# Two-part transformer with several attention kinds, MLP and gated feed-forward layers

A Trainium2 kernel in raw Bass, and a series of changes to it. Each change is traced through the code, then its result is given.

Weight chunks stream by DMA into two `W_raw` slots; the Scalar engine copies each into `W_hi`, and the Vector engine subtracts to get the remainder `W_lo`. The Tensor engine forms the weight products by matmuls on these halves into `PS`, three per term in `natural_chunk` and `down_chunk`, and the Vector and Scalar engines carry the sums into `T0`, `T1`, `T2`, `X` or regions of the shared buffer `U`. Norm stages square and scale `X` or `MEM`, transpose the result, and split it into the two halves of `XN`. Every engine walks the same list of stages in its own stream, with loops inside a stage. Explicit semaphores order them: for example `chunk_done` for finished chunks, `acc_read` for drained sums, `h_done` for hidden results and `x_new` for the residual.

## The inputs

The reference program's inputs, by name, type and shape:

~~~text
x: float32 [1, 256, 1024]
norm_mix: float32 [2, 1024]
norm_mlp: float32 [2, 1024]
norm_final: float32 [1024]
ev_w_in: float32 [1, 1024, 1952]
ev_rpb: float32 [1, 8, 15, 31]
ev_q_norm: float32 [1, 256]
ev_w_uq: float32 [1, 256, 768]
ev_kv_norm: float32 [1, 128]
ev_w_ukv: float32 [1, 128, 1024]
ev_w_o: float32 [1, 1024, 1024]
od_w_in: float32 [1, 1024, 9216]
od_w_o: float32 [1, 1024, 1024]
mlp_w1: float32 [2, 1024, 4096]
mlp_w2: float32 [2, 4096, 1024]
mem_2: float32 [1, 256, 1024]
ffn_norm_2: float32 [2, 2, 1024]
ffn_w_gate_up_2: float32 [2, 2, 1024, 5632]
ffn_w_down_2: float32 [2, 2, 2816, 1024]
mix_norm_2: float32 [2, 1024]
mem_norm_2: float32 [1024]
mem_w_kv_2: float32 [2, 1024, 1024]
a_w_in_2: float32 [1, 1024, 3584]
a_conv_w_2: float32 [1, 3, 1024]
a_w_out_2: float32 [1, 1536, 1024]
kv_norm_2: float32 [1024]
w_kvf_2: float32 [1024, 2056]
b_f_2: float32 [8]
b_w_q_2: float32 [1, 1024, 1536]
b_w_out_2: float32 [1, 1536, 1024]
final_norm_2: float32 [1024]
~~~

## The kernel

This version passes the check below. Parts that the changes do not touch are left out, as marked.

~~~python
from contextlib import ExitStack
import numpy as np
import concourse.bass as bass
from concourse import mybir
F32 = mybir.dt.float32
F32R = mybir.dt.float32r
ALU = mybir.AluOpType
ACT = mybir.ActivationFunctionType
AXIS = mybir.AxisListType
P = 128
S = 256
TT = S // P
D = 1024
KD = D // P
CH = 2048
TCOLS = CH // KD
EPS = 1e-6
NEG = -1e30
NA_H, NA_W = 8, 512
DIL_G, DIL_H = 3, 16
FF1, FF2 = 4096, 2816
ROWS, GRID = 4, 64
SLOTS = 6
CONST = {}
# ... lines 25 to 30 left out
NCONST = _at
GAINS = {}
# ... lines 33 to 39 left out
NGAIN = _at
class Count:
    def __init__(self, sem):
        self.sem, self.n, self.dyn = sem, 0, 0
    def inc(self, ins):
        self.n += 1
        ins.then_inc(self.sem, 1)
    def value(self):
        return self.dyn + self.n
def repeat(engine, n, body, counts=(), straight=False):
    if straight or n < 2:
        for i in range(n):
            body(i)
        return
    with engine.Fori(0, n) as i:
        start = [c.n for c, _ in counts]
        for c, per in counts:
            c.dyn = i * per
        body(i)
        for (c, per), was in zip(counts, start):
            assert c.n - was == per, (c.n, was, per)
            c.dyn, c.n = 0, was + per * n
class Plan:
    def __init__(self):
        self.stages, self.g, self.u, self.down = [], 0, 0, 0
    def add(self, kind, name, chunks=0, uses=0, **more):
        st = dict(kind=kind, name=name, g=self.g, u=self.u, n=chunks, down=self.down, **more)
        self.g += chunks
        self.u += uses
        self.down += kind == "down"
        self.stages.append(st)
        return st
def make_plan(w):
    p = Plan()
    def norm(gain, src="x"):
        p.add("norm", "norm_" + gain, gain=GAINS[gain], src=src)
    def up(name, weight, col, chunks, **more):
        p.add("up", name, chunks, chunks, w=weight, col=col, **more)
    def natural(name, weight, col, blocks, ncols=512, **more):
        p.add("natural", name, 2 * blocks, blocks, w=weight, col=col, blocks=blocks,
              ncols=ncols, **more)
    def down(name, weight, rows, scale=1.0, ncols=D, ks=2, after="x", src="h", **more):
        p.add("down", name, rows // (ks * P), 0, w=weight, scale=scale, ncols=ncols, ks=ks,
              after=after, src=src, **more)
# ... lines 84 to 134 left out
def build_program(nc, a, out):
# ... lines 136 to 152 left out
    with ctx:
        def sb(name, shape, dt=F32):
            return ctx.enter_context(nc.sbuf_tensor(name, shape, dt))
        def sem(name):
            return ctx.enter_context(nc.semaphore(name))
# ... lines 158 to 160 left out
        XN = sb("XN", [P, KD, 2, S], F32R)
        SX = sb("SX", [P, 2, 2, 2 * S], F32R)
        X = sb("X", [P, TT, D])
        K = sb("K", [P, NCONST])
        G = sb("G", [P, NGAIN])
        GF = sb("GF", [P, D])
# ... lines 167 to 170 left out
        ST = sb("ST", [P, 64])
        U = sb("U", [P, 25088])
        PS = ctx.enter_context(nc.psum_tensor("PS", [P, 8, 512], F32))
        const = lambda name: K[:, CONST[name][0]:CONST[name][1]]
        ident = const("ident")
        def region(at, n):
            return U[:, at:at + n]
        H0 = 0
        XS = region(0, 2 * D).rearrange("p (t n) -> p t n", t=TT)
        R = dict(na_qk=2048, na_v=4096, mla_qn=5120, mla_kn=6656, latent=8192, lat_s=9024,
                 c=9792, mla_v=10560, mla_qT=11584, mla_kT=13632, na_bias=15680,
                 sm=18752, pt=21824)
        DIL0, DIL_SIZE = 2048, 6144
        RD = dict(sm=DIL0 + DIL_G * DIL_SIZE, pt=DIL0 + DIL_G * DIL_SIZE + 3072)
# ... lines 185 to 187 left out
        RB = dict(mem=18944, mem_k0=7680, mem_k1=8704, mem_v0=9728, mem_v1=10752, fox_k=11776,
                  fox_v=13824, fox_q=15872, mem_q=17920, ck=18944, sm=20992, pt=24064)
        MEM = region(RB["mem"], 2 * D).rearrange("p (t n) -> p t n", t=TT)
# ... lines 191 to 196 left out
        gain_in = sem("gain_in")
        x_in, mem_in = sem("x_in"), sem("mem_in")
        raw_full = [sem("raw_full0"), sem("raw_full1")]
        w_hi = sem("w_hi")
        w_lo = sem("w_lo")
        chunk_done = sem("chunk_done")
        acc_read = sem("acc_read")
        cross_out = sem("cross_out")
        h_done = sem("h_done")
        st_hi, st_lo = sem("st_hi"), sem("st_lo")
        x_new = sem("x_new")
        n_sq = sem("n_sq")
        n_rstd = sem("n_rstd")
        n_scaled = sem("n_scaled")
        n_tr = sem("n_tr")
        n_hi = sem("n_hi")
        n_lo = sem("n_lo")
        silu_out = sem("silu_out")
        rope_in, rope_sum = sem("rope_in"), sem("rope_sum")
        rope_tr, rope_kept = sem("rope_tr"), sem("rope_kept")
        mla_a, mla_p, mla_t, mla_r = sem("mla_a"), sem("mla_p"), sem("mla_t"), sem("mla_r")
        f_v, f_a, f_t = sem("f_v"), sem("f_a"), sem("f_t")
        s_score, s_soft, s_exp, s_norm = sem("s_score"), sem("s_soft"), sem("s_exp"), sem("s_norm")
        s_pt, s_pte, s_pv = sem("s_pt"), sem("s_pte"), sem("s_pv")
        bias_in, bias_ready = sem("bias_in"), sem("bias_ready")
        dve_chain, act_chain, pool_chain = sem("dve_chain"), sem("act_chain"), sem("pool_chain")
        out_done = sem("out_done")
        def head(what, h):
            if what == "na":
                pb = 64 * (h % 2)
                q = region(R["na_qk"] + (h // 2) * S, S)[pb:pb + 64, :]
                k = region(R["na_qk"] + (4 + h // 2) * S, S)[pb:pb + 64, :]
                v = lambda g, kt: region(R["na_v"] + kt * 512 + h * 64, 64)
                y = region(H0 + (h // 2) * S, S)[pb:pb + 64, :]
                return dict(G=1, q=[q], k=[k], v=v, y=y, pb=pb, scale=64 ** -0.5, bias="na", R=R, h=h)
            if what == "mla":
                pb = 64 * (h % 2)
                q = region(R["mla_qT"] + h * S, S)[0:96, :]
                k = region(R["mla_kT"] + h * S, S)[0:96, :]
                v = lambda g, kt: region(R["mla_v"] + kt * 512 + h * 64, 64)
                y = region(H0 + (4 + h // 2) * S, S)[pb:pb + 64, :]
                return dict(G=1, q=[q], k=[k], v=v, y=y, pb=pb, scale=96 ** -0.5, bias=None, R=R, h=h)
            if what == "dil":
                pb, blk, pair = 64 * (h % 2), h // 8, h // 2
                q = [region(DIL0 + g * DIL_SIZE + pair * S, S)[pb:pb + 64, :] for g in range(3)]
                k = [region(DIL0 + g * DIL_SIZE + 2048 + pair * S, S)[pb:pb + 64, :] for g in range(3)]
                v = lambda g, kt: region(DIL0 + g * DIL_SIZE + 4096 + blk * 1024 + kt * 512
                                         + (h % 8) * 64, 64)
                y = region(H0 + pair * S, S)[pb:pb + 64, :]
                return dict(G=3, q=q, k=k, v=v, y=y, pb=pb, scale=64 ** -0.5, bias="dil", R=RD, h=h)
            if what == "fox":
                q = region(RB["fox_q"] + h * S, S)
                k = region(RB["fox_k"] + h * S, S)
                v = lambda g, kt: region(RB["fox_v"] + (h // 4) * 1024 + kt * 512 + (h % 4) * P, P)
                y = region(H0 + h * S, S)
                return dict(G=1, q=[q], k=[k], v=v, y=y, pb=0, scale=P ** -0.5, bias="fox", R=RB, h=h)
            l = int(what[3])
            q = region(RB["mem_q"] + h * S, S)
            k = region(RB[f"mem_k{l}"] + h * S, S)
            v = lambda g, kt: region(RB[f"mem_v{l}"] + kt * 512 + h * P, P)
            y = region(H0 + (8 + h) * S, S)
            return dict(G=1, q=[q], k=[k], v=v, y=y, pb=0, scale=P ** -0.5, bias=None, R=RB, h=h)
        heads, n_groups = [], 0
        h_count = 0
        n_norm = n_final = 0
        for st in stages:
            st["h0"] = h_count
            if st["kind"] == "attend":
                st["a0"] = len(heads)
# ... lines 266 to 335 left out
        def e_out_done(n):
            for st in stages:
                if st["kind"] == "attend" and st["a0"] <= n < st["a0"] + len(st["what"]):
                    return st["h0"] + n - st["a0"] + 1
        def raw_count(g, slot):
            if isinstance(g, int):
                return 16 * (g // 2 + 1)
            return g * 8 + (16 if slot == 0 else 8)
        def down_src(st, j):
            if st["src"] == "c":
                at = R["c"] + (0 if st["name"] == "uq" else 2 * S)
                return region(at, st["ks"] * S)
            return U[:, bass.ds(H0 + j * 2 * S, 2 * S)]
        def operands_ready(eng, st):
            eng.wait_ge(acc_read, st["u"])
            if st["name"] == "even":
                eng.wait_ge(mla_a, 2)
                eng.wait_ge(mla_p, 3)
            if st["name"] == "dilated":
                eng.wait_ge(rope_kept, 4 * DIL_G)
            if st["name"] == "fox":
                eng.wait_ge(dve_chain, 1)
# ... lines 358 to 362 left out
            def load(g, slot, src, ks, n):
                if not isinstance(g, int) or g >= 2:
                    sp.wait_ge(w_lo, 2 * (g - 1))
                dst = W_raw[:, slot, 0:ks * n].rearrange("p (k n) -> p k n", k=ks)
                sp.dma_start(dst, src).then_inc(raw_full[slot], 16)
# ... lines 368 to 372 left out
                    def body(i):
                        for s in range(2):
                            load(g0 + 2 * i + s, slots[s],
                                 w_[:, :, bass.ds(st["col"] + (2 * i + s) * TCOLS, TCOLS)], KD, TCOLS)
                    repeat(sp, n // 2, body, straight=g0 == 0)
                elif kind == "glu":
                    def body(i):
                        for s in range(2):
                            load(g0 + 2 * i + s, slots[s],
                                 w_[:, :, bass.ds(s * FF2 + i * TCOLS, TCOLS)], KD, TCOLS)
# ... lines 383 to 390 left out
                    def body(i):
                        for c in range(2):
                            load(g0 + 2 * i + c, slots[c],
                                 w_[:, 4 * c:4 * c + 4, bass.ds(i * 512, 512)], 4, 512)
# ... lines 395 to 405 left out
                    def body(i):
                        for s in range(2):
                            load(g0 + 2 * i + s, slots[s],
                                 w_[:, bass.ds((2 * i + s) * ks, ks), :], ks, st["ncols"])
# ... lines 410 to 417 left out
        def _(pe):
            mm, tr = nc.tensor.matmul, nc.tensor.transpose
            def chunk_ready(g):
                pe.wait_ge(w_lo, 2 * g + 2)
            def acc_free(u):
                if not isinstance(u, int) or u >= 2:
                    pe.wait_ge(acc_read, u - 1)
            def wT(tile, slot, k, fb):
                return tile[:, slot, k * TCOLS + fb * P:k * TCOLS + (fb + 1) * P]
# ... lines 427 to 443 left out
            def three(bank, xh, xl, wh, wl, start, stop):
                mm(bank, xh, wh, start=start, stop=False)
                mm(bank, xh, wl, start=False, stop=False)
                return mm(bank, xl, wh, start=False, stop=stop)
            def natural_chunk(g, slot, pair, c, ncols):
                chunk_ready(g)
                for t in range(TT):
                    for ks in range(4):
                        k, n = 4 * c + ks, slice(ks * ncols, (ks + 1) * ncols)
                        last = three(PS[:, 2 * pair + t, 0:ncols],
                                     XN[:, k, 0, t * P:(t + 1) * P], XN[:, k, 1, t * P:(t + 1) * P],
                                     W_hi[:, slot, n], W_lo[:, slot, n], k == 0, k == KD - 1)
                last.then_inc(chunk_done, 1)
            def down_chunk(st, g, staged, slot, first, final):
                chunk_ready(g)
                pe.wait_ge(st_lo, staged)
                ncols, ks_n = st["ncols"], st["ks"]
                for t in range(TT):
                    for ks in range(ks_n):
                        x = slice(ks * S + t * P, ks * S + (t + 1) * P)
                        for b in range(2):
                            lo, hi = b * 512, min(ncols, b * 512 + 512)
                            n = slice(ks * ncols + lo, ks * ncols + hi)
                            last = three(PS[:, 4 + 2 * t + b, 0:hi - lo],
                                         SX[:, slot, 0, x], SX[:, slot, 1, x],
                                         W_hi[:, slot, n], W_lo[:, slot, n],
                                         first and ks == 0, final and ks == ks_n - 1)
                last.then_inc(chunk_done, 1)
            staged = 0
            pe.wait_ge(consts_in, 32)
            for st in stages:
                g0, u0, n, kind = st["g"], st["u"], st["n"], st["kind"]
                slots, pairs = (g0 % 2, (g0 + 1) % 2), (u0 % 2, (u0 + 1) % 2)
                if kind == "norm":
                    i = st["i"]
                    if u0:
                        pe.wait_ge(acc_read, u0)
                    pe.wait_ge(n_scaled, 2 * i_norm(st) + 2)
                    for b in range(4):
                        for k in (2 * b, 2 * b + 1):
                            for t in range(TT):
                                at = (k % 2) * S + t * P
                                last = tr(PS[:, b, at:at + P], XS[:, t, k * P:(k + 1) * P], ident)
                        last.then_inc(n_tr, 1)
                    pe.wait_ge(n_lo, 4 * st["k"] + 4)
                elif kind in ("up", "glu"):
                    def body(i):
                        for s in range(2):
                            up_chunk(g0 + 2 * i + s, u0 + 2 * i + s, slots[s], pairs[s])
                    repeat(pe, n // 2, body, straight=g0 == 0)
                elif kind == "conv":
                    for c in range(n):
                        up_chunk(g0 + c, u0 + c, (g0 + c) % 2, (u0 + c) % 2)
                elif kind == "natural":
                    for b in range(st["blocks"]):
                        acc_free(u0 + b)
                        for c in range(2):
                            natural_chunk(g0 + 2 * b + c, slots[c], (u0 + b) % 2, c, st["ncols"])
                elif kind == "dilated_in":
                    def turn(i, b, q):
                        pe.wait_ge(rope_sum, 4 * i + b + 1)
                        if q >= 2:
                            pe.wait_ge(rope_kept, 4 * i + b - 1)
                        elif not isinstance(i, int):
                            pass
                        for pr in range(4):
                            for t in range(TT):
                                last = tr(PS[:, 4 + 2 * (b % 2) + pr // 2,
                                             (pr % 2) * S + t * P:(pr % 2) * S + (t + 1) * P],
# ... lines 513 to 515 left out
                    def body(i):
                        for b in range(6):
                            acc_free(u0 + 6 * i + b)
                            for c in range(2):
                                natural_chunk(g0 + 12 * i + 2 * b + c, slots[c], (u0 + b) % 2, c, 512)
                            if 1 <= b <= 4:
                                turn(i, b - 1, b - 1)
                    repeat(pe, DIL_G, body)
                elif kind == "forget":
                    chunk_ready(g0)
# ... lines 526 to 532 left out
                    last.then_inc(chunk_done, 1)
                    pe.wait_ge(f_v, 2)
                    tri, ls = const("tri"), T1[:, 80:96]
                    for q in range(TT):
# ... lines 537 to 545 left out
                elif kind == "down":
                    for j in (0,) if n > 1 else ():
                        down_chunk(st, g0, staged + 1, g0 % 2, True, False)
                    if n == 1:
                        if st["name"] == "ukv":
                            pe.wait_ge(x_new, st["x0"])
                        down_chunk(st, g0, staged + 1, g0 % 2, True, True)
                    mid = max(n - 2, 0)
                    def body(i):
                        for s in range(2):
                            down_chunk(st, g0 + 1 + 2 * i + s, staged + 2 + 2 * i + s,
                                       (g0 + 1 + s) % 2, False, False)
# ... lines 558 to 561 left out
                elif kind == "mla_in":
                    pe.wait_ge(acc_read, u0)
                    pe.wait_ge(mla_p, 1)
                    lat = region(R["lat_s"], 768)
                    for b in range(3):
# ... lines 567 to 570 left out
                elif kind == "mla_qk":
                    pe.wait_ge(mla_p, 2)
                    for src, bank in ((R["mla_qn"], 4), (R["mla_kn"], 0)):
                        for h in range(8):
# ... lines 575 to 579 left out
                elif kind == "attend":
                    a0, m = st["a0"], len(st["what"])
                    def scores(n):
# ... lines 583 to 585 left out
                        for prev in e["score_prev"]:
                            if heads[prev]["bias"]:
                                pe.wait_ge(s_soft, prev + 1)
                            else:
                                pe.wait_ge(s_exp, 2 * prev + 2)
                        for t in range(TT):
                            for g in range(e["G"]):
# ... lines 593 to 596 left out
                    def values(n):
                        e = heads[n]
                        pe.wait_ge(s_norm, n + 1)
                        for g in range(e["G"]):
                            if e["pt_prev"][g]:
                                pe.wait_ge(s_pte, e["pt_prev"][g])
                            for kt in range(TT):
                                for t in range(TT):
# ... lines 605 to 609 left out
                        if n >= 2:
                            pe.wait_ge(h_done, e_out_done(n - 2))
                        d = 64 if e["pb"] or e["bias"] in ("na", "dil") or e["scale"] == 96 ** -0.5 else P
                        o = PS[e["pb"]:e["pb"] + d, 6 + n % 2, 0:S]
                        for g in range(e["G"]):
                            pe.wait_ge(s_pte, e["group0"] + g + 1)
                            for kt in range(TT):
                                last = mm(o, e["v"](g, kt), e["ptile"][g][:, kt * S:(kt + 1) * S],
# ... lines 618 to 626 left out
        def _(act):
            A = nc.scalar.activation
            def split_hi(g, slot):
                if not isinstance(g, int) or g >= 2:
                    act.wait_ge(chunk_done, g - 1)
                act.wait_ge(raw_full[slot], raw_count(g, slot))
                for h in range(2):
                    A(W_hi[:, slot, halves(slot, h)], W_raw[:, slot, halves(slot, h)],
                      ACT.Copy).then_inc(w_hi, 1)
            def ahead(g, slot):
                if not isinstance(g, int) or g + 1 < G_TOTAL:
                    split_hi(g + 1, 1 - slot)
            def cross(g, u, pair):
                act.wait_ge(chunk_done, g + 1)
                if not isinstance(u, int) or u >= 2:
                    act.wait_ge(acc_read, u - 1)
                A(T0[:, pair, :].rearrange("p (f t) -> p f t", f=2),
                  PS[:, 2 * pair:2 * pair + 2, S:2 * S], ACT.Copy).then_inc(cross_out, 1)
            def stage_hi(st, j, g, slot):
                if st["src"] == "c":
                    act.wait_ge(h_done, st["h0"])
                elif st["each"]:
                    act.wait_ge(h_done, st["h0"] - n_made(st) + j + 1)
                else:
                    act.wait_ge(h_done, st["h0"])
                act.wait_ge(chunk_done, g - 1)
                A(SX[:, slot, 0, 0:st["ks"] * S], down_src(st, j), ACT.Copy).then_inc(st_hi, 1)
            split_hi(0, 0)
            for st in stages:
                g0, u0, n, kind = st["g"], st["u"], st["n"], st["kind"]
                slots, pairs = (g0 % 2, (g0 + 1) % 2), (u0 % 2, (u0 + 1) % 2)
                if kind in ("norm", "final"):
                    i = i_norm(st)
                    src = MEM if st.get("src") == "mem" else X
                    if st.get("src") == "mem":
                        act.wait_ge(mem_in, 16)
                        act.wait_ge(x_new, st["x0"])
                    elif st["x0"] == 0:
                        act.wait_ge(x_in, 16)
                    for t in range(TT):
                        if st.get("src") != "mem" and st["x0"]:
                            act.wait_ge(x_new, st["x0"] - 1 + t)
                        if i:
                            act.wait_ge(n_scaled, 2 * i)
                        A(XS[:, t, :], src[:, t, :], ACT.Square,
                          accum_out=ST[:, t:t + 1]).then_inc(n_sq, 1)
                    if kind == "norm":
                        for b in range(4):
                            act.wait_ge(n_tr, 4 * st["k"] + b + 1)
                            if b == 0:
                                act.wait_ge(chunk_done, g0) if g0 else None
                            for k in (2 * b, 2 * b + 1):
                                last = A(XN[:, k, 0, :], PS[:, b, (k % 2) * S:(k % 2 + 1) * S],
                                         ACT.Copy, scale=G[:, st["gain"] + k:st["gain"] + k + 1])
                            last.then_inc(n_hi, 1)
                elif kind in ("up", "conv", "natural"):
                    def body(i):
                        for s in range(2):
                            ahead(g0 + 2 * i + s, slots[s])
                            if kind != "natural":
                                cross(g0 + 2 * i + s, u0 + 2 * i + s, pairs[s])
                    repeat(act, n // 2, body, straight=g0 == 0)
                elif kind == "glu":
                    def body(i):
                        for s in range(2):
                            ahead(g0 + 2 * i + s, slots[s])
                            cross(g0 + 2 * i + s, u0 + 2 * i + s, pairs[s])
                            if s == 0:
                                act.wait_ge(acc_read, u_of(st) + 2 * i + 1)
                                act.wait_ge(h_done, st["h0"] + i)
                                A(T3[:], T1[:], ACT.Silu).then_inc(silu_out, 1)
                    repeat(act, n // 2, body)
                elif kind == "dilated_in":
                    def keep(i, b):
                        act.wait_ge(rope_tr, 4 * i + b + 1)
                        at = i * DIL_SIZE + (DIL0 + (b // 2) * 2048 + (b % 2) * 1024)
                        A(U[:, bass.ds(at, 1024)],
                          PS[:, 4 + 2 * (b % 2):6 + 2 * (b % 2), :].rearrange("p b n -> p (b n)"),
                          ACT.Copy).then_inc(rope_kept, 1)
                    def body(i):
                        for b in range(6):
                            for c in range(2):
                                ahead(g0 + 12 * i + 2 * b + c, slots[c])
                            if b >= 2:
                                keep(i, b - 2)
                    repeat(act, DIL_G, body)
                elif kind == "down":
                    def body(i):
                        for s in range(2):
                            stage_hi(st, 2 * i + s, g0 + 2 * i + s, slots[s])
                            ahead(g0 + 2 * i + s, slots[s])
                    repeat(act, n // 2, body)
                    if n % 2:
                        stage_hi(st, n - 1, g0 + n - 1, (g0 + n - 1) % 2)
                        ahead(g0 + n - 1, (g0 + n - 1) % 2)
                elif kind == "forget":
                    ahead(g0, slots[0])
                    act.wait_ge(f_v, 1)
                    A(T1[:, 32:48], T1[:, 16:32], ACT.Exp, scale=-1.0).then_inc(f_a, 1)
                    act.wait_ge(f_a, 1)
                    A(T1[:, 48:64], T1[:, 32:48], ACT.Ln, bias=1.0).then_inc(f_a, 1)
                elif kind == "mla_in":
                    act.wait_ge(acc_read, u_of(st))
                    lat = region(R["latent"], 832)
                    for t in range(TT):
# ... lines 732 to 736 left out
                elif kind == "mla_qk":
                    act.wait_ge(mla_t, 2)
                    A(region(R["mla_qT"], 2048)[0:96, :],
                      PS[0:96, 4:8, :].rearrange("p b n -> p (b n)"), ACT.Copy).then_inc(mla_a, 1)
                elif kind == "attend":
                    a0, m = st["a0"], len(st["what"])
                    def exps(n):
                        e = heads[n]
                        act.wait_ge(s_soft, n + 1)
                        w_ = e["G"] * S
                        for t in range(TT):
                            src = e["probs"] if e["bias"] else e["scores"]
                            A(e["probs"][:, t * w_:(t + 1) * w_], src[:, t * w_:(t + 1) * w_], ACT.Exp,
                              bias=e["mx"][:, t:t + 1], scale=1.0 if e["bias"] else e["scale"],
                              accum_out=e["z"][:, t:t + 1]).then_inc(s_exp, 1)
                    def keep_pt(n):
                        e = heads[n]
                        for g in range(e["G"]):
                            act.wait_ge(s_pt, e["group0"] + g + 1)
                            if n:
                                act.wait_ge(s_pv, n - 1 if e["G"] == 1 and n > 1 else n)
                            A(e["ptile"][g], PS[:, e["pt_banks"][g], :], ACT.Copy).then_inc(s_pte, 1)
                    exps(a0)
# ... lines 760 to 764 left out
        def _(dve):
            V = nc.vector
            chain = Count(dve_chain)
            def link(ins):
                chain.inc(ins)
                dve.wait_ge(dve_chain, chain.value())
            def split_lo(g, slot):
                for h in range(2):
                    dve.wait_ge(w_hi, 2 * g + h + 1)
                    V.tensor_tensor(W_lo[:, slot, halves(slot, h)], W_raw[:, slot, halves(slot, h)],
                                    W_hi[:, slot, halves(slot, h)], ALU.subtract).then_inc(w_lo, 1)
            def ahead(g, slot):
                if not isinstance(g, int) or g + 1 < G_TOTAL:
                    split_lo(g + 1, 1 - slot)
            def add_halves(st, dst, u, pair):
                dve.wait_ge(cross_out, u - u_of(st) + cross0(st) + 1)
                return V.tensor_tensor(dst.rearrange("p (f t) -> p f t", f=2),
                                       PS[:, 2 * pair:2 * pair + 2, 0:S],
                                       T0[:, pair, :].rearrange("p (f t) -> p f t", f=2), ALU.add)
# ... lines 784 to 786 left out
            for st in stages:
                g0, u0, n, kind = st["g"], st["u"], st["n"], st["kind"]
                slots, pairs = (g0 % 2, (g0 + 1) % 2), (u0 % 2, (u0 + 1) % 2)
                if kind in ("norm", "final"):
                    i = i_norm(st)
                    src = MEM if st.get("src") == "mem" else X
                    if kind == "final":
# ... lines 794 to 800 left out
                            V.tensor_tensor(X[:, t, :], XS[:, t, :], GF[:], ALU.mult).then_inc(x_new, 1)
                        else:
                            V.tensor_scalar(XS[:, t, :], src[:, t, :], ST[:, t:t + 1], None,
                                            ALU.mult).then_inc(n_scaled, 1)
                    if kind == "norm":
                        for b in range(4):
                            dve.wait_ge(n_hi, 4 * st["k"] + b + 1)
                            for k in (2 * b, 2 * b + 1):
                                last = V.scalar_tensor_tensor(
                                    XN[:, k, 1, :], PS[:, b, (k % 2) * S:(k % 2 + 1) * S],
                                    G[:, st["gain"] + k:st["gain"] + k + 1], XN[:, k, 0, :],
                                    ALU.mult, ALU.subtract)
                            last.then_inc(n_lo, 1)
                elif kind == "up":
                    at = dest_at[st["dest"]]
                    def body(i):
                        for s in range(2):
                            g, c = g0 + 2 * i + s, 2 * i + s
                            ahead(g, slots[s])
                            dve.wait_ge(chunk_done, g + 1)
                            dst = U[:, bass.ds(at + c * 512, 512)]
                            if st["post"] == "copy":
                                add_halves(st, dst, u0 + c, pairs[s]).then_inc(acc_read, 1)
                            else:
                                dve.wait_ge(h_done, st["h0"] + c)
                                add_halves(st, T1[:], u0 + c, pairs[s]).then_inc(acc_read, 1)
                                dve.wait_ge(acc_read, u0 + c + 1)
                                V.scalar_tensor_tensor(dst, T1[:], 0.0, T1[:], ALU.max,
                                                       ALU.mult).then_inc(h_done, 1)
                    repeat(dve, n // 2, body, straight=g0 == 0)
                elif kind == "glu":
                    def body(i):
                        ahead(g0 + 2 * i, slots[0])
                        dve.wait_ge(chunk_done, g0 + 2 * i + 1)
                        dve.wait_ge(h_done, st["h0"] + i)
                        add_halves(st, T1[:], u0 + 2 * i, pairs[0]).then_inc(acc_read, 1)
                        ahead(g0 + 2 * i + 1, slots[1])
                        dve.wait_ge(chunk_done, g0 + 2 * i + 2)
                        add_halves(st, T2[:], u0 + 2 * i + 1, pairs[1]).then_inc(acc_read, 1)
                        dve.wait_ge(acc_read, u0 + 2 * i + 2)
                        dve.wait_ge(silu_out, silu0(st) + i + 1)
                        V.tensor_tensor(U[:, bass.ds(H0 + i * 512, 512)], T3[:], T2[:],
                                        ALU.mult).then_inc(h_done, 1)
                    repeat(dve, n // 2, body)
                elif kind == "natural":
                    ncols = st["ncols"]
                    for b in range(st["blocks"]):
                        for c in range(2):
                            ahead(g0 + 2 * b + c, slots[c])
                        dve.wait_ge(chunk_done, g0 + 2 * b + 2)
                        p = (u0 + b) % 2
                        at = dest_at[st["dest"]] + b * 1024
                        V.tensor_copy(region(at, 2 * ncols).rearrange("p (t n) -> p t n", t=2),
                                      PS[:, 2 * p:2 * p + 2, 0:ncols]).then_inc(acc_read, 1)
                elif kind == "dilated_in":
                    cosd, sind = const("cosd"), const("sind")
                    def wide(table, t, lo, hi):
                        return table[:, t * 64 + lo:t * 64 + hi].unsqueeze(1).to_broadcast([P, 8, hi - lo])
                    def body(i):
                        for b in range(6):
                            for c in range(2):
                                ahead(g0 + 12 * i + 2 * b + c, slots[c])
                            dve.wait_ge(chunk_done, g0 + 12 * i + 2 * b + 2)
                            p = (u0 + b) % 2
                            if b >= 4:
                                at = i * DIL_SIZE + (DIL0 + 4096 + (b - 4) * 1024)
                                V.tensor_copy(U[:, bass.ds(at, 1024)],
                                              PS[:, 2 * p:2 * p + 2, :].rearrange("p b n -> p (b n)")
                                              ).then_inc(acc_read, 1)
                                continue
                            if b:
                                dve.wait_ge(rope_sum, 4 * i + b)
                            for t in range(TT):
                                x = PS[:, 2 * p + t, :].rearrange("p (h d) -> p h d", h=8)
                                m1 = rope_m1[:, t * 512:(t + 1) * 512].rearrange("p (h d) -> p h d", h=8)
                                m2 = rope_m2[:, t * 512:(t + 1) * 512].rearrange("p (h d) -> p h d", h=8)
                                V.tensor_tensor(m1, x, wide(cosd, t, 0, 64), ALU.mult)
                                V.tensor_tensor(m2[:, :, 0:32], x[:, :, 32:64],
                                                wide(sind, t, 0, 32), ALU.mult)
                                last = V.tensor_tensor(m2[:, :, 32:64], x[:, :, 0:32],
                                                       wide(sind, t, 32, 64), ALU.mult)
                            last.then_inc(acc_read, 1)
                    repeat(dve, DIL_G, body)
                elif kind == "conv":
                    cu2 = conv_cu[:, :, 2:S + 2]
                    link(V.memset(conv_cu[:, :, 0:2], 0.0))
                    for c in range(4):
# ... lines 888 to 905 left out
                        V.tensor_tensor(region(H0 + c * 512, 512), conv_acc.rearrange("p f t -> p (f t)"),
                                        conv_b, ALU.mult).then_inc(h_done, 1)
                        dve.wait_ge(h_done, st["h0"] + c + 1)
                elif kind == "down":
                    def body(i):
                        for s in range(2):
                            ahead(g0 + 2 * i + s, slots[s])
# ... lines 913 to 942 left out
                elif kind == "mla_in":
# ... lines 944 to 967 left out
                    for b in range(3):
                        col = GAINS["q_norm"] + b if b < 2 else GAINS["ckv_norm"]
                        V.tensor_scalar(region(R["c"] + b * S, S), PS[:, b // 2, (b % 2) * S:(b % 2 + 1) * S],
                                        G[:, col:col + 1], None, ALU.mult).then_inc(h_done, 1)
                elif kind == "mla_qk":
                    dve.wait_ge(mla_t, 3)
# ... lines 974 to 993 left out
                elif kind == "attend":
                    a0, m = st["a0"], len(st["what"])
                    def soft(n):
# ... lines 997 to 1012 left out
                        elif e["bias"] == "na":
                            if n == a0:
                                dve.wait_ge(bias_ready, 1)
                            for t in range(TT):
                                at = R["na_bias"] + e["h"] * SLOTS * GRID + (2 - 2 * t) * GRID
                                last = V.scalar_tensor_tensor(pr[:, t, :], sc[:, t, :], e["scale"],
                                                              region(at, S), ALU.mult, ALU.add)
# ... lines 1020 to 1041 left out
                        last.then_inc(s_norm, 1)
                    def output(n):
                        e = heads[n]
                        dve.wait_ge(s_pv, n + 1)
                        d = e["y"].shape[0]
                        V.tensor_copy(e["y"], PS[e["pb"]:e["pb"] + d, 6 + n % 2, 0:S]).then_inc(h_done, 1)
                    soft(a0)
                    for n_ in range(a0, a0 + m):
                        if n_ + 1 < a0 + m:
                            soft(n_ + 1)
                        normalise(n_)
                        if n_ > a0:
                            output(n_ - 1)
                    output(a0 + m - 1)
        @block.gpsimd
        def _(pool):
            chain = Count(pool_chain)
            chain.inc(nc.gpsimd.memset(ST[:, 62:64], -0.5))
            pool.dma_start(K[:], a["const"]).then_inc(consts_in, 16)
            pool.dma_start(G[:], a["gains"]).then_inc(consts_in, 16)
            gains = (a["norm_final"], a["final_norm_2"])
            wide = lambda v: v.rearrange("(o n) -> o n", o=1).to_broadcast([P, D])
            pool.dma_start(GF[:], wide(gains[0])).then_inc(gain_in, 16)
            bias = region(R["na_bias"], NA_H * SLOTS * GRID)
            pool.dma_start(bias, a["na_bias"]).then_inc(bias_in, 16)
            pool.wait_ge(bias_in, 16)
            pool.wait_ge(consts_in, 32)
            rows = NA_H * SLOTS
            view = bias.rearrange("p (r n) -> p r n", r=rows)
            nc.gpsimd.tensor_tensor(view, view, const("window").unsqueeze(1).to_broadcast([P, rows, GRID]),
                                    ALU.add).then_inc(bias_ready, 1)
            def rstd(cols, width, done):
                chain.inc(nc.gpsimd.tensor_scalar(cols, cols, 1.0 / width, EPS, ALU.mult, ALU.add))
                pool.wait_ge(pool_chain, chain.value())
                nc.gpsimd.tensor_tensor(cols, cols, ST[:, 62:62 + cols.shape[1]], ALU.pow).then_inc(done, 1)
            for st in stages:
                g0, n, kind = st["g"], st["n"], st["kind"]
                if kind in ("norm", "final"):
                    for t in range(TT):
                        pool.wait_ge(n_sq, 2 * i_norm(st) + t + 1)
                        rstd(ST[:, t:t + 1], D, n_rstd)
                if kind == "mla_in":
                    pool.wait_ge(mla_a, 1)
                    rstd(ST[:, 4:6], 256, mla_r)
                    rstd(ST[:, 6:8], 128, mla_r)
                if kind == "down":
                    def body(i, js=(0, 1)):
                        for s in js:
                            j, slot = 2 * i + s, (g0 + s) % 2
                            pool.wait_ge(st_hi, staged0(st) + j + 1)
                            nc.gpsimd.tensor_tensor(SX[:, slot, 1, 0:st["ks"] * S], down_src(st, j),
                                                    SX[:, slot, 0, 0:st["ks"] * S],
                                                    ALU.subtract).then_inc(st_lo, 1)
                    repeat(pool, n // 2, body)
                    if n % 2:
                        body(n // 2, (0,))
                    if st["name"] == "od_o":
                        pool.wait_ge(x_new, st["x0"] + 2)
                        pool.dma_start(MEM, a["mem_2"][0].rearrange("(t p) n -> p t n", p=P)
                                       ).then_inc(mem_in, 16)
                elif kind == "dilated_in":
                    def body(i):
                        for b in range(4):
                            pool.wait_ge(acc_read, u_of(st) + 6 * i + b + 1)
                            if b >= 2:
                                pool.wait_ge(rope_tr, 4 * i + b - 1)
                            nc.gpsimd.tensor_tensor(rope_out[:, b % 2, :], rope_m1, rope_m2,
                                                    ALU.add).then_inc(rope_sum, 1)
                    repeat(pool, DIL_G, body)
                elif kind == "final" and not st["out"]:
                    pool.wait_ge(x_new, st["x0"] + 2)
                    pool.dma_start(GF[:], wide(gains[1])).then_inc(gain_in, 16)
def _constants():
    p, k = np.arange(P), np.arange(S)
    tokens = np.arange(S).reshape(TT, P)
    out = np.zeros((P, NCONST), np.float32)
    def put(name, value):
        lo, hi = CONST[name]
        out[:, lo:hi] = np.asarray(value, np.float32).reshape(P, hi - lo)
# ... lines 1121 to 1141 left out
_WEIGHTS = ["x", "norm_final", "ev_w_in", "ev_w_uq", "ev_w_ukv", "ev_w_o", "od_w_in", "od_w_o",
            "mlp_w1", "mlp_w2", "mem_2", "ffn_w_gate_up_2", "ffn_w_down_2", "mem_w_kv_2",
            "a_w_in_2", "a_w_out_2", "w_kvf_2", "b_w_q_2", "b_w_out_2", "final_norm_2"]
def kernel(**inputs):
# ... lines 1146 to 1166 left out
    handles = {k: nc.dram_tensor(f"in_{k}", v.shape, mybir.dt.from_np(v.dtype),
                                 kind="ExternalInput").ap() for k, v in arrays.items()}
    out = nc.dram_tensor("out_x", (1, S, D), F32, kind="ExternalOutput").ap()
# ... lines 1170 to 1173 left out
~~~

## The check

Each version is built for the chip and then run in the instruction-level simulator with its race detector on. The run must end, and the outputs must be finite and agree with the reference within bounds. A version can fail by a data race (a PSUM bank conflict among them), a semaphore race, a deadlock, NaN or inf, wrong values, a read of memory that it has not written, or a refusal by the build. The simulator fills memory that was never written with NaN and refuses most reads of bytes that still belong to an earlier tile.

## Change 1, to the kernel above

~~~diff
--- before.py
+++ after.py
@@ -832,7 +832,6 @@
                     def body(i):
                         ahead(g0 + 2 * i, slots[0])
                         dve.wait_ge(chunk_done, g0 + 2 * i + 1)
-                        dve.wait_ge(h_done, st["h0"] + i)
                         add_halves(st, T1[:], u0 + 2 * i, pairs[0]).then_inc(acc_read, 1)
                         ahead(g0 + 2 * i + 1, slots[1])
                         dve.wait_ge(chunk_done, g0 + 2 * i + 2)
~~~

The change removes the Vector engine's `h_done` wait before the first `add_halves` of each `glu` turn, the one that writes `T1`. Two things are to be checked: whether the preceding turn's `Silu` has finished reading `T1` before `add_halves` overwrites it, and whether the preceding turn's multiply has finished reading `T2` before the second `add_halves` overwrites it.

`A(T3[:], T1[:], ACT.Silu)` reads `T1` and raises `silu_out` once per turn. Ahead of its multiply the Vector stream holds `dve.wait_ge(silu_out, silu0(st) + i + 1)`; in turn i - 1 that asks for `silu0(st) + i`, the count which turn's `Silu` gives. All Vector instructions of turn i stand behind that wait, so `T1` has been read before it is overwritten. Turn 0 has no preceding `Silu` in its stage. The stage has 2816 / 256 = 11 turns.

The multiply of turn i - 1 reads `T2` and raises `h_done` to `st["h0"] + i` when it completes. In turn i the Scalar engine does the first `cross`, then `act.wait_ge(h_done, st["h0"] + i)`, then `Silu`, and only after these the second `cross`. A turn adds two to `cross_out`, and the second `add_halves` waits for the second of them. The chain runs multiply, `h_done`, Scalar wait, second `cross`, `cross_out`, write of `T2`. The same Scalar wait protects `T3`, so both buffers stay ordered.

Verdict: it passes the check.

Result: the version passed the check.

## Change 2, to the kernel above

~~~diff
--- before.py
+++ after.py
@@ -218,7 +218,8 @@
         f_v, f_a, f_t = sem("f_v"), sem("f_a"), sem("f_t")
         s_score, s_soft, s_exp, s_norm = sem("s_score"), sem("s_soft"), sem("s_exp"), sem("s_norm")
         s_pt, s_pte, s_pv = sem("s_pt"), sem("s_pte"), sem("s_pv")
-        bias_in, bias_ready = sem("bias_in"), sem("bias_ready")
+        bias_ready = sem("bias_ready")
+        gain_free = sem("gain_free")
         dve_chain, act_chain, pool_chain = sem("dve_chain"), sem("act_chain"), sem("pool_chain")
         out_done = sem("out_done")
         def head(what, h):
@@ -485,7 +486,7 @@
                                 at = (k % 2) * S + t * P
                                 last = tr(PS[:, b, at:at + P], XS[:, t, k * P:(k + 1) * P], ident)
                         last.then_inc(n_tr, 1)
-                    pe.wait_ge(n_lo, 4 * st["k"] + 4)
+                    pe.wait_ge(n_lo, 4 * i_norm(st) + 4)
                 elif kind in ("up", "glu"):
                     def body(i):
                         for s in range(2):
@@ -1063,8 +1064,8 @@
             wide = lambda v: v.rearrange("(o n) -> o n", o=1).to_broadcast([P, D])
             pool.dma_start(GF[:], wide(gains[0])).then_inc(gain_in, 16)
             bias = region(R["na_bias"], NA_H * SLOTS * GRID)
-            pool.dma_start(bias, a["na_bias"]).then_inc(bias_in, 16)
-            pool.wait_ge(bias_in, 16)
+            pool.dma_start(bias, a["na_bias"]).then_inc(mem_in, 16)
+            pool.wait_ge(mem_in, 16)
             pool.wait_ge(consts_in, 32)
             rows = NA_H * SLOTS
             view = bias.rearrange("p (r n) -> p r n", r=rows)
~~~

The change counts the `na_bias` load on `mem_in` instead of `bias_in`, declares `gain_free`, and makes the Tensor engine's `n_lo` wait use `i_norm(st)` instead of `st["k"]`. Two things are to be checked: whether the Scalar engine's `mem_in` wait of 16 still implies that `MEM` has landed, and whether `n_lo` can reach `4 * i_norm(st) + 4` at every norm stage.

`pool.dma_start(bias, a["na_bias"]).then_inc(mem_in, 16)` is issued before Pool's first stage, and Pool waits there until `mem_in` is 16. The load of `MEM` comes only after the `od_o` stage and takes `mem_in` from 16 to 32. The Scalar engine's `act.wait_ge(mem_in, 16)` is therefore met by the bias load alone. Its `x_new` wait counts Vector writes, which order the start of the `MEM` load and not its landing. The Trainium skill's DMA page says that only the full increment means all data landed, and here that is 32. `ACT.Square` thus reads `MEM`, inside `U`, with nothing ordering it after the DMA's write.

`n_lo` rises four times per `norm` stage and never in a `final`. `i_norm(st)` also numbers `final` stages, since the `n_sq` waits for both kinds use it. A norm behind a `final` asks for four increments too many, and the Tensor engine would stall. In the memory norm, `Square` opens the stage and that wait closes it, so the unordered read comes first.

Verdict: it fails with a data race.

Result: the version failed with a data race.

~~~text
RaceCondition: Single-core race (core 0)
READ(U) without proper synchronization with prior op WRITE(U) that updates mem_in to 32, but this READ only waited on mem_in >= 16. The prior op is SDMA packets on SWDGE queue 0 (qPoolDynamic) engines 0,1,2,3,4,5,6,7,8,9,10,11,12,13,14,15 (#4 on engine 0).
Prior Instruction I-10266 :  PL DMACopy wait:S[x_new]>=10 out=[dt.float32@U_set+18944:[[25088, 128], [1024, 2], [1, 1024]]] in=[dt.float32@in_mem_2_set:[[1024, 128], [131072, 2], [1, 1024]]] queue=qPoolDynamic mode=Copy oob_is_err=True cce_op=AluOpType.bypass single_packet=False ant_dge_precooked=False  update:S[mem_in]+=16
[cut]
~~~

## Change 3, on top of change 1

~~~diff
--- before.py
+++ after.py
@@ -218,7 +218,8 @@
         f_v, f_a, f_t = sem("f_v"), sem("f_a"), sem("f_t")
         s_score, s_soft, s_exp, s_norm = sem("s_score"), sem("s_soft"), sem("s_exp"), sem("s_norm")
         s_pt, s_pte, s_pv = sem("s_pt"), sem("s_pte"), sem("s_pv")
-        bias_in, bias_ready = sem("bias_in"), sem("bias_ready")
+        bias_ready = sem("bias_ready")
+        gain_free = sem("gain_free")
         dve_chain, act_chain, pool_chain = sem("dve_chain"), sem("act_chain"), sem("pool_chain")
         out_done = sem("out_done")
         def head(what, h):
@@ -485,7 +486,7 @@
                                 at = (k % 2) * S + t * P
                                 last = tr(PS[:, b, at:at + P], XS[:, t, k * P:(k + 1) * P], ident)
                         last.then_inc(n_tr, 1)
-                    pe.wait_ge(n_lo, 4 * st["k"] + 4)
+                    pe.wait_ge(n_lo, 4 * i_norm(st) + 4)
                 elif kind in ("up", "glu"):
                     def body(i):
                         for s in range(2):
@@ -693,7 +694,6 @@
                             cross(g0 + 2 * i + s, u0 + 2 * i + s, pairs[s])
                             if s == 0:
                                 act.wait_ge(acc_read, u_of(st) + 2 * i + 1)
-                                act.wait_ge(h_done, st["h0"] + i)
                                 A(T3[:], T1[:], ACT.Silu).then_inc(silu_out, 1)
                     repeat(act, n // 2, body)
                 elif kind == "dilated_in":
@@ -822,7 +822,6 @@
                             if st["post"] == "copy":
                                 add_halves(st, dst, u0 + c, pairs[s]).then_inc(acc_read, 1)
                             else:
-                                dve.wait_ge(h_done, st["h0"] + c)
                                 add_halves(st, T1[:], u0 + c, pairs[s]).then_inc(acc_read, 1)
                                 dve.wait_ge(acc_read, u0 + c + 1)
                                 V.scalar_tensor_tensor(dst, T1[:], 0.0, T1[:], ALU.max,
@@ -1062,8 +1061,8 @@
             wide = lambda v: v.rearrange("(o n) -> o n", o=1).to_broadcast([P, D])
             pool.dma_start(GF[:], wide(gains[0])).then_inc(gain_in, 16)
             bias = region(R["na_bias"], NA_H * SLOTS * GRID)
-            pool.dma_start(bias, a["na_bias"]).then_inc(bias_in, 16)
-            pool.wait_ge(bias_in, 16)
+            pool.dma_start(bias, a["na_bias"]).then_inc(mem_in, 16)
+            pool.wait_ge(mem_in, 16)
             pool.wait_ge(consts_in, 32)
             rows = NA_H * SLOTS
             view = bias.rearrange("p (r n) -> p r n", r=rows)
~~~

The change drops the `h_done` waits before `Silu` and before the `up` write of `T1`, moves the `na_bias` load's count to `mem_in`, declares `gain_free`, and bases the `n_lo` wait on `i_norm(st)`. Two things are to be checked: whether `n_lo` reaches `4 * i_norm(st) + 4` at every norm stage, and whether `mem_in` at 16 still implies that `MEM` has landed.

`n_lo` rises four times per `norm` stage only, while `i_norm(st)` also counts `final` stages, so a norm behind a `final` asks for four too many. `mem_in` reaches 16 from the `na_bias` load, so the Scalar wait no longer covers `MEM`. Both faults need a `final` or the `mem_2` load to have gone by; `T1` needs only two chunks of a squaring `up` stage.

There chunk c's `scalar_tensor_tensor` reads `T1` and raises `h_done`; chunk c + 1's `add_halves` overwrites `T1`. The waits left between the two are `chunk_done`, `cross_out` and the `w_hi` waits of `ahead`. The matmuls behind them need `W_lo` from the `ahead` of chunk c, issued before that read, and `cross` needs, besides `chunk_done`, only the `acc_read` of chunk c - 1. The `w_hi` waits of the next `ahead` do not follow `h_done` either. No semaphore orders the read before the write, a race on `T1`.

On the chip two `split_lo` subtractions separate the pair in the strict FIFO Vector queue, so harm there is unlikely; the detector's rule is broken all the same.

Verdict: it fails with a data race.

Result: the version failed with a data race.

~~~text
RaceCondition: Single-core race (core 0)
WRITE(T1) without proper synchronization with prior op READ(T1) which is DVE instruction #198, but this WRITE is only synchronized with DVE instructions through #197.
Prior Instruction I-8185 : DVE TensorScalarPtr out=[dt.float32@U_set:R[DVE_tmp_8183][[25088, 128], [1, 512]]] in=[dt.float32@T1_set:[[512, 128], [1, 512]], 0, dt.float32@T1_set:[[512, 128], [1, 512]]] op0=AluOpType.max reverse0=False op1=AluOpType.mult reverse1=False apply_transpose=False is_tensor_scalar_addr=False is_scalar_tensor_tensor=True is_tensor_tensor_scan=False negate_second_output=False  update:S[h_done]++1
[cut]
~~~
